# A change to a kernel

A Trainium2 kernel in raw Bass. Each change is traced through the code before it is run; then its result is given, and at the end why.

## The inputs

From the reference program:

~~~python
D_MODEL = 1024
BATCH = 1
SEQ = 512
DEPTH = 2
N_MIXERS = 2
N_RWKV = (DEPTH + N_MIXERS - 1) // N_MIXERS
N_MLA = DEPTH // N_MIXERS
NORM_EPS = 1e-6
RWKV_HEAD = 64
RWKV_HEADS = D_MODEL // RWKV_HEAD
DECAY_LORA = 64
ICLR_LORA = 64
VRES_LORA = 32
GATE_LORA = 160
GN_EPS = 64e-5
MLA_HEADS = 16
QK_NOPE = 64
QK_ROPE = 32
V_HEAD = 64
Q_LORA = 384
KV_LORA = 256
ROPE_THETA = 10000.0
Q_BLOCK = 128
N_EXPERTS = 16
EXPERT_FF = 1024
EC_CAPACITY = 2
kernel_name = 'hybrid_rwkv7_mla_ecmoe_encoder'
~~~

The reference program's inputs, by name, type and shape:

~~~text
x: float32 [1, 512, 1024]
positions: int32 [1, 512]
norm_mix_g: float32 [2, 1024]
norm_ffn_g: float32 [2, 1024]
rw_mu: float32 [1, 6, 1024]
rw_wr: float32 [1, 1024, 1024]
rw_wk: float32 [1, 1024, 1024]
rw_wv: float32 [1, 1024, 1024]
rw_wo: float32 [1, 1024, 1024]
rw_w0: float32 [1, 2, 1024]
rw_w1: float32 [1, 2, 1024, 64]
rw_w2: float32 [1, 2, 64, 1024]
rw_a0: float32 [1, 2, 1024]
rw_a1: float32 [1, 2, 1024, 64]
rw_a2: float32 [1, 2, 64, 1024]
rw_g1: float32 [1, 1024, 160]
rw_g2: float32 [1, 160, 1024]
rw_kk: float32 [1, 1024]
rw_ka: float32 [1, 1024]
rw_rk: float32 [1, 16, 64]
rw_gn_g: float32 [1, 1024]
rw_gn_b: float32 [1, 1024]
rw_v0: float32 [0, 1024]
rw_v1: float32 [0, 1024, 32]
rw_v2: float32 [0, 32, 1024]
mla_w_in: float32 [1, 1024, 672]
mla_q_norm_g: float32 [1, 384]
mla_kv_norm_g: float32 [1, 256]
mla_w_uq: float32 [1, 384, 1536]
mla_w_ukv: float32 [1, 256, 2048]
mla_q_head_g: float32 [1, 96]
mla_k_head_g: float32 [1, 96]
mla_w_o: float32 [1, 1024, 1024]
moe_router: float32 [2, 1024, 16]
moe_w_gate: float32 [2, 16, 1024, 1024]
moe_w_up: float32 [2, 16, 1024, 1024]
moe_w_down: float32 [2, 16, 1024, 1024]
~~~

## The kernel

This version passes the check below. Parts that the changes do not touch are left out, as marked.

~~~python
from contextlib import ExitStack
import numpy as np
import concourse.bass as bass
from concourse import mybir
F32 = mybir.dt.float32
I32 = mybir.dt.int32
ALU = mybir.AluOpType
ACT = mybir.ActivationFunctionType
AX = mybir.AxisListType.X
P = 128
D = 1024
S = 512
NT = S // P
ND = D // P
NORM_EPS = 1e-6
# ... lines 16 to 25 left out
NOPE = 64
ROPE = 32
VH = 64
QL = 384
KVL = 256
QK = NOPE + ROPE
HALF = ROPE // 2
THETA = 10000.0
NE = 16
FF = 1024
CAP = 2 * S // NE
NB = 8
RING = 10
CHUNK = ND * 512
CPP = 12
V_MU, V_KK, V_KA, V_W0, V_A0, V_GNG, V_GNB, V_RK, V_N = 0, 6, 7, 8, 10, 12, 13, 14, 15
class Jobs:
    def __init__(self, order, count=(0,) * NB):
        self.at, self.count = {}, list(count)
        for name, bank in order:
            self.count[bank] += 1
            self.at[name] = (bank, self.count[bank])
    def __getitem__(self, name):
        return self.at[name]
def trunk(nc, a):
    with ExitStack() as ctx:
        sem = lambda name: ctx.enter_context(nc.semaphore(name))
        sb = lambda name, shape, dt=F32: ctx.enter_context(nc.sbuf_tensor(name, shape, dt))
        ARENA = 51 * 1024
        arena = sb("arena", [P, ARENA])
        ident = sb("ident", [P, P])
        small = sb("small", [P, 640])
        small_at = [0]
        def tiny(n):
            o = small_at[0]
            small_at[0] += n
            assert small_at[0] <= 640
            return small[:, o:o + n]
        def place(start):
            at = [start]
            def take(*shape):
                n = int(np.prod(shape))
                v = arena[:, at[0]:at[0] + n]
                at[0] += n
                assert at[0] <= ARENA, at[0]
                if len(shape) > 1:
                    names = "abcde"[:len(shape)]
                    v = v.rearrange(f"p ({' '.join(names)}) -> p {' '.join(names)}",
                                    **{c: s for c, s in zip(names, shape)})
                return v
            take.at = at
            return take
        banks06 = ctx.enter_context(nc.psum_tensor("banks06", [P, 6 * 512], F32))
        ps = [banks06[:, b * 512:(b + 1) * 512] for b in range(6)]
        ps += [ctx.enter_context(nc.psum_tensor(f"bank{b}", [P, 512], F32)) for b in range(6, NB)]
        KEPT = 7
        RING0 = ARENA - KEPT * CHUNK
# ... lines 83 to 85 left out
        x_sb = common(NT, D)
        h_tok = common(NT, D)
        hT = common(ND, S)
        AFTER_H = common.at[0]
        ring += [four(hT.rearrange("p k s -> p (k s)")), four(h_tok.rearrange("p t d -> p (t d)")), four(arena[:, RING0 - CHUNK:RING0])]
        pre = place(AFTER_H)
        gain_row = pre(D)
# ... lines 93 to 145 left out
        cols = tiny(V_N * ND)
# ... lines 147 to 153 left out
        mhalf = tiny(16)
        table = tiny(1)
        ssum = tiny(4)
        rstd4 = tiny(4)
# ... lines 158 to 187 left out
        token_i = fin(NT).bitcast(I32)
        assert fin.at[0] <= RING0 - ND * NE
        router_sb = arena[:, RING0 - ND * NE:RING0].rearrange("p (k n) -> p k n", k=ND)
# ... lines 191 to 208 stand in the diff
        cos8, sin8 = mla(NT * 2, HALF), mla(NT * 2, HALF)
        ang, red, rnd = mla(NT, HALF), mla(NT, HALF), mla(NT, HALF)
        freq = mla(HALF)
# ... lines 212 to 223 stand in the diff
        nmx = tiny(8)
        lsum = tiny(8)
        linv = tiny(8)
        rmax = tiny(NT)
        rsum_t = tiny(NT)
        full = [sem(f"bank_full{b}") for b in range(NB)]
        free = [sem(f"bank_free{b}") for b in range(NB)]
        sq_ready = sem("squares_summed")
        rstd_ready = sem("rstd_ready")
        h_ready = sem("h_ready")
# ... lines 234 to 241 left out
        ksq_ready = sem("ksq_ready")
# ... lines 243 to 262 left out
        slot_ready = sem("slot_ready")
        iota_ready = sem("iota_ready")
        pick_ready = sem("pick_ready")
# ... lines 266 to 271 stand in the diff
        red_ready = sem("angles_reduced")
        trig_ready = sem("trig_ready")
        freq_ready = sem("freq_ready")
        krstd_ready = sem("krstd_ready")
        k_ready = sem("k_ready")
        qksq_ready = sem("qksq_ready")
        qkss_ready = sem("qkss_ready")
        qkrstd_ready = sem("qkrstd_ready")
        qk_ready = sem("qk_ready")
        max_ready = sem("max_ready")
        prob_ready = sem("prob_ready")
        banks = full + free
        norm_sems = banks + [sq_ready, rstd_ready, h_ready]
        start_sems = [sq_ready, rstd_ready, h_ready, consts_ready, mix_ready, shift_ready, diff_ready, scaled_ready, mixg_ready, gate_ready]
        prep_sems = banks + [cols_ready, ksq_ready, knorm_clamped, knorm_root, cum_ready, exps_ready, operands_ready]
        y_sems = [ycen_ready, ysq_ready, yvar_ready, yrstd_ready, ynorm_ready, ydone_ready]
# ... lines 288 to 295 stand in the diff
        go = {e: sem(f"go_{e}") for e in ("pe", "act", "dve", "sp")}
        ld_x = [sem(f"ld_x_tile{t}") for t in range(NT)]
        ld_x2 = sem("ld_x2")
        ld_gain = [sem(f"ld_gain{n}") for n in range(4)]
# ... lines 300 to 311 left out
        ld_mla = sem("ld_mla")
        ld_pair2 = sem("ld_pair2")
# ... lines 314 to 322 left out
        def meet(eng, name):
            eng.drain().then_inc(arrive_sp if name == "sp" else arrive, 1)
            eng.wait_ge(go[name], 1)
            eng.sem_clear(go[name])
        def meet_pool(pool, used, names=("pe", "act", "dve")):
            pool.drain()
            pool.wait_ge(arrive, 3)
            pool.sem_clear(arrive)
            if "sp" in names:
                pool.wait_ge(arrive_sp, 1)
                pool.sem_clear(arrive_sp)
            numbers = sorted(s.num for s in used)
            while numbers:
                n = 1
                while n < len(numbers) and numbers[n] == numbers[0] + n:
                    n += 1
                pool.sem_clear(range(numbers[0], numbers[0] + n))
                numbers = numbers[n:]
            for n in names:
                pool.sem_inc(go[n], 1)
        def open_job(pe, jobs, name):
            b, n = jobs[name]
            if n > 1:
                pe.wait_ge(free[b], n - 1)
            return ps[b]
        def job_full(eng, jobs, name):
            b, n = jobs[name]
            eng.wait_ge(full[b], n)
            return ps[b]
# ... lines 352 to 388 stand in the diff
            nc.gpsimd.iota(jj[:, 0:P], [[1, P]], base=0, channel_multiplier=0)
            nc.gpsimd.memset(tw, 1.0)
            pool.drain()
# ... lines 392 to 434 left out
        order = []
# ... lines 436 to 459 left out
        order = [("cols", 4)]
# ... lines 461 to 477 left out
        def prep_pe(pe, piece, jb, u):
# ... lines 479 to 481 left out
            if piece[0] == "kn":
                b = open_job(pe, jb, ("kn", u))
                pe.wait_ge(ksq_ready, u + 1)
                nc.tensor.matmul(b[:, :], head_ones, kraw, start=True, stop=True).then_inc(full[jb[("kn", u)][0]], 1)
            if piece[0] == "wa":
                d = piece[1]
                for kind, w, src, q in (("w", w2_sl, lora_w, half[d]), ("a", a2_sl, lora_a, half[1 - d])):
                    b = open_job(pe, jb, (f"{kind}{d}", u))
                    nc.tensor.matmul(b[:, :], w[q, :], src[q, :], start=True, stop=True).then_inc(full[jb[(f"{kind}{d}", u)][0]], 1)
        def prep_act(act, piece, jb, u):
            if piece[0] == "r":
                b = job_full(act, jb, ("r", u))
                nc.scalar.copy(rT, b[:, :]).then_inc(free[jb[("r", u)][0]], 1)
            if piece[0] == "k":
                b = job_full(act, jb, ("k", u))
                act.wait_ge(cols_ready, u + 1)
                nc.scalar.activation(kraw, b[:, :], ACT.Square, scale=pc[:, V_KK:V_KK + 1]).then_inc(ksq_ready, 1)
                nc.scalar.copy(kT, b[:, :]).then_inc(free[jb[("k", u)][0]], 1)
# ... lines 500 to 502 left out
            if piece[0] == "wa":
# ... lines 504 to 508 left out
                for kind, dst, hc in (("w", tw, d), ("a", ta, 2 + d)):
                    b = job_full(act, jb, (f"{kind}{d}", u))
                    nc.scalar.activation(dst, b[:, :], ACT.Tanh, bias=half_col[:, hc:hc + 1], scale=0.5).then_inc(free[jb[(f"{kind}{d}", u)][0]], 1)
# ... lines 512 to 577 left out
        def start_pe(pe):
            pe.wait_ge(ld_vec, 16 * 8)
            b = open_job(pe, pj, "cols")
            nc.tensor.transpose(b[:, 0:V_N * ND], vec_rows[0:V_N * ND, :], ident[0:V_N * ND, 0:V_N * ND]).then_inc(full[pj["cols"][0]], 1)
# ... lines 582 to 669 left out
            nc.vector.tensor_copy(cols, b[:, 0:V_N * ND]).then_inc(free[pj["cols"][0]], 1)
# ... lines 671 to 674 left out
                nc.vector.tensor_copy(hT[:, 4:8, t * P:(t + 1) * P], b[:, :].rearrange("p (k s) -> p k s", k=4)).then_inc(free[pj[("tr", t, 1)][0]], 1)
# ... lines 676 to 948 left out
        def y_feature(act, bank, n, pair):
            act.wait_ge(full[bank], n)
            nc.scalar.activation(ytok_flat, ps[bank][:, :], ACT.Identity, bias=cols[:, bass.ds(pair + V_GNB * ND, 1)],
                                 scale=cols[:, bass.ds(pair + V_GNG * ND, 1)]).then_inc(free[bank], 1)
# ... lines 953 to 955 left out
        def pairs_act(act):
            for u in range(NPAIR):
# ... lines 958 to 1004 left out
                for n in range(NCH - 1):
# ... lines 1006 to 1010 left out
                    last = nc.scalar.activation(states[:, 1, n + 1, :], ps[rj[("N", 1, u)][0]][:, token(c)], ACT.Identity,
                                                scale=end_dec[u % 2][:, 1, c:c + 1])
# ... lines 1013 to 1154 left out
        order = []
# ... lines 1156 to 1161 left out
        def out_pe(pe, n):
# ... lines 1163 to 1171 left out
            def turn_x(t):
                pe.wait_ge(x_ready, t + 1)
                for i in range(2):
                    b = open_job(pe, oj, ("tr", t, i))
                    for k in range(4):
                        last = nc.tensor.transpose(b[:, tile(k)], x_sb[:, t, tile(4 * i + k)], ident[:, :])
                    last.then_inc(full[4 + i], 1)
# ... lines 1179 to 1303 left out
        def load_gain(sp, n):
            layer, which = divmod(n, 2)
            g = a[("norm_mix_g", "norm_ffn_g")[which]][layer:layer + 1, :]
            sp.dma_start(gain_row, g.to_broadcast([P, D])).then_inc(ld_gain[n], 16)
# ... lines 1308 to 1328 left out
            nc.vector.tensor_copy(workT[0:NE, :], b[0:NE, :]).then_inc(free[oj["at"][0]], 1)
# ... lines 1330 to 1349 left out
        def picks(dve, first):
            for gated in range(2):
                for t in range(NT):
                    for e in range(2):
                        o = slice(e * CAP, (e + 1) * CAP)
                        at = slot[:, t, first + e:first + e + 1]
# ... lines 1356 to 1360 left out
        PAIRS = NE // 2
        COMB = [7, 5, 6, 7, 5, 6, 7, 5]
        order = []
# ... lines 1364 to 1368 left out
        xjs = [Jobs(order, oj.count) for oj in ojs]
# ... lines 1370 to 1374 left out
        def arrived(pe, layer, g, k):
# ... lines 1376 to 1380 left out
            elif k == 0:
                pe.wait_ge(ld_chunk[s], (whole_chunks(s, g + 1) + whole_chunks(s, CPP * PAIRS) * layer) * 16)
# ... lines 1383 to 1402 left out
        def moe_pe(pe, layer):
# ... lines 1404 to 1406 left out
            for i in range(PAIRS):
# ... lines 1408 to 1422 left out
                def down(e, h):
                    chunk_into(("down", i, e), 8 + 2 * e + h, hidT[e][:, 4 * h:4 * h + 4, :])
# ... lines 1425 to 1456 left out
        def moe_act(act, layer):
            xj = xjs[layer]
            for i in range(PAIRS):
                for z in range(2):
                    b = job_full(act, xj, ("x", i, z))
                    nc.scalar.copy(xeT[:, 4 * z:4 * z + 4, :].rearrange("p k s -> p (k s)"), b[:, :]).then_inc(free[z], 1)
                for e in range(2):
# ... lines 1464 to 1466 left out
                    nc.scalar.activation(th, b[:, :], ACT.Tanh, scale=0.5).then_inc(tanh_ready, 1)
# ... lines 1468 to 1484 left out
        def moe_dve(dve, layer):
# ... lines 1486 to 1490 left out
            for i in range(PAIRS):
                b = job_full(dve, xj, ("comb", i))
                nc.vector.tensor_copy(combT, b[:, :]).then_inc(free[2], 1)
                for e in range(2):
                    dve.wait_ge(tanh_ready, 2 * i + e + 1)
                    nc.vector.scalar_tensor_tensor(th, th, 1.0, ps[3][:, :], ALU.add, ALU.mult).then_inc(free[3], 1)
# ... lines 1497 to 1524 left out
        def chunk_read(sp, layer, g):
            xj = xjs[layer]
            i, c = divmod(g, CPP)
            if c % 2:
                name = (("gate", i, 0), ("up", i, 0), ("gate", i, 1), ("up", i, 1), ("down", i, 0), ("down", i, 1))[c // 2]
                sp.wait_ge(full[xj[name][0]], xj[name][1])
            else:
                sp.wait_ge(chunk_used[layer], i * (CPP // 2) + c // 2 + 1)
        def load_experts(sp, layer):
# ... lines 1534 to 1538 left out
            for t in range(NT):
# ... lines 1540 to 1545 left out
                sp.dma_start(rows[:, t, :], h_tok[:, t, :]).then_inc(h_stored[layer], 16)
# ... lines 1547 to 1553 left out
            sp.wait_ge(ld_rows[layer], 16)
            load_chunk(sp, layer, KEPT + 2)
            for g in range(RING, CPP * PAIRS):
# ... lines 1557 to 1614 stand in the diff
            nc.vector.tensor_tensor(red, pos_f.unsqueeze(2).to_broadcast([P, NT, HALF]), freq.unsqueeze(1).to_broadcast([P, NT, HALF]), ALU.mult)
            dve.drain()
            nc.vector.tensor_scalar(rnd, red, float(1.0 / (2.0 * np.pi)), 12582912.0, ALU.mult, ALU.add)
# ... lines 1618 to 1624 left out
            for c in (c1, c2, c3):
                nc.vector.scalar_tensor_tensor(red, rnd, -float(c), red, ALU.mult, ALU.add)
                dve.drain()
            nc.vector.tensor_scalar(red, red, 3.1415925, -3.1415925, ALU.min, ALU.max)
            dve.drain()
# ... lines 1630 to 1645 stand in the diff
            dve.drain()
            nc.vector.tensor_reduce(krope_ss, k_rope, AX, ALU.add)
            dve.drain()
            nc.vector.tensor_tensor(k_rope, raw, head_gain[:, 1, NOPE:].unsqueeze(1).to_broadcast([P, NT, ROPE]), ALU.mult)
# ... lines 1650 to 1655 stand in the diff
        def number(names):
            return Jobs([(x, n % NB) for n, x in enumerate(names)])
        names = []
        for u in range(NPAIR):
            kv_, q_, tk_, tq_ = prep_names(u) if u < NPAIR - 1 else ([], [], [], [])
# ... lines 1661 to 1671 stand in the diff
                    for j in range(n):
                        last = nc.tensor.matmul(b[:, y * width:(y + 1) * width], cT[:, n0 + j, t * P:(t + 1) * P], w[:, j, :],
                                                start=(j == 0), stop=(j == n - 1))
                last.then_inc(full[jobs[(kind, u, z)][0]], 1)
        def turn_heads(pe, jobs, kind, u, tok):
            for h in range(2):
                b = open_job(pe, jobs, (kind, u, h))
                for t in range(NT):
                    last = nc.tensor.transpose(b[0:QK, t * P:(t + 1) * P], tok[:, 2 * t + h, :], ident[:, :])
                last.then_inc(full[jobs[(kind, u, h)][0]], 1)
        def keys_act(act, jobs, u, v):
            if u > 0:
                act.wait_ge(full[jobs[("Tk", u - 1, 1)][0]], jobs[("Tk", u - 1, 1)][1])
# ... lines 1685 to 1691 stand in the diff
            if u > 0:
                act.wait_ge(full[jobs[("Tq", u - 1, 1)][0]], jobs[("Tq", u - 1, 1)][1])
            for z in range(2):
                b = job_full(act, jobs, ("q", u, z))
                nc.scalar.activation(q_sq[:, 4 * z:4 * z + 4, :].rearrange("p g c -> p (g c)"), b[:, 0:4 * QK], ACT.Square).then_inc(qksq_ready, 1)
                nc.scalar.copy(q_tok[:, 4 * z:4 * z + 4, :].rearrange("p g c -> p (g c)"), b[:, 0:4 * QK]).then_inc(free[jobs[("q", u, z)][0]], 1)
        def turned_act(act, jobs, kind, u, dst, col):
            b = job_full(act, jobs, (kind, u, 0))
            nc.scalar.activation(dst[0:QK, :], b[0:QK, :], ACT.Identity, scale=gain_cols[0:QK, col:col + 1]).then_inc(free[jobs[(kind, u, 0)][0]], 1)
        def turned_dve(dve, jobs, kind, u, dst, col):
# ... lines 1702 to 1708 stand in the diff
                                    krope_ss.unsqueeze(2).to_broadcast([P, NT, 2]), ALU.add).then_inc(qkss_ready, 1)
        def keys_scale_dve(dve, jobs, u):
            job_read(dve, jobs, ("kv", u, 1))
            dve.wait_ge(krstd_ready, u + 1)
            nc.vector.tensor_tensor(k_tok[:, :, 0:NOPE], k_tok[:, :, 0:NOPE], krstd.unsqueeze(2).to_broadcast([P, 8, NOPE]), ALU.mult)
            for h in range(2):
                nc.vector.tensor_tensor(k_tok[:, :, NOPE:].rearrange("p (t h) c -> p t h c", h=2)[:, :, h, :], k_rope,
                                        krstd.rearrange("p (t h) -> p t h", h=2)[:, :, h:h + 1].to_broadcast([P, NT, ROPE]), ALU.mult)
            dve.drain().then_inc(k_ready, 1)
        def keys_pool(pool, u):
            pool.wait_ge(qkss_ready, 2 * u + 1)
            nc.gpsimd.tensor_scalar(kss, kss, 1.0 / QK, NORM_EPS, ALU.mult, ALU.add)
            pool.drain()
            nc.gpsimd.tensor_tensor(krstd, kss, mhalf[:, 0:8], ALU.pow).then_inc(krstd_ready, 1)
# ... lines 1723 to 1729 left out
        def queries_dve(dve, jobs, u):
            dve.wait_ge(qksq_ready, 2 * u + 2)
            nc.vector.tensor_reduce(qss, q_sq, AX, ALU.add).then_inc(qkss_ready, 1)
            job_read(dve, jobs, ("q", u, 1))
            x = q_tok[:, :, NOPE:]
            nc.vector.tensor_tensor(x, x, head_gain[:, 0, NOPE:].unsqueeze(1).to_broadcast([P, 8, ROPE]), ALU.mult)
            dve.drain()
            rotate(dve, x, rtmp, cos8, sin8)
            dve.drain().then_inc(qk_ready, 1)
        def queries_pool(pool, u, parity):
            pool.wait_ge(qkss_ready, 2 * u + 2)
            nc.gpsimd.tensor_scalar(qss, qss, 1.0 / QK, NORM_EPS, ALU.mult, ALU.add)
            pool.drain()
            nc.gpsimd.tensor_tensor(q_scale[parity], qss, mhalf[:, 0:8], ALU.pow)
            pool.drain()
# ... lines 1745 to 1768 stand in the diff
        def attn_pe(pe):
            for u in range(NPAIR):
                more = u < NPAIR - 1
                if u > 0:
                    job_read(pe, aj, ("Tk", u - 1, 0))
                    job_read(pe, aj, ("Tk", u - 1, 1))
                for h in range(2):
# ... lines 1776 to 1781 left out
                    if h == 0 and more:
                        pe.wait_ge(ld_pair2, (u + 2) * 32)
# ... lines 1784 to 1786 left out
                for h in range(2):
# ... lines 1788 to 1793 left out
                    if h == 0 and more:
                        pe.wait_ge(k_ready, u + 1)
# ... lines 1796 to 1803 left out
                if more:
                    pe.wait_ge(qk_ready, u + 1)
                    turn_heads(pe, aj, "Tq", u, q_tok)
        def attn_act(act):
            for u in range(NPAIR):
                more = u < NPAIR - 1
                for h in range(2):
                    if u > 0:
                        act.wait_ge(full[aj[("PT", u - 1, h, NT - 1)][0]], aj[("PT", u - 1, h, NT - 1)][1])
                    for t in range(NT):
# ... lines 1814 to 1816 left out
                        nc.scalar.activation(prob[h][:, t, :], b[:, :], ACT.Exp, bias=nmx[:, n:n + 1],
                                             scale=q_scale[u % 2][:, 2 * t + h:2 * t + h + 1], accum_out=lsum[:, n:n + 1])
# ... lines 1819 to 1823 left out
                for h in range(2):
                    for t in (0, 2):
                        b = job_full(act, aj, ("PT", u, h, t))
                        nc.scalar.copy(probT[h][:, t, :], b[:, :]).then_inc(free[aj[("PT", u, h, t)][0]], 1)
# ... lines 1828 to 1830 left out
                nc.scalar.copy(hT[:, u, :], b[:, :]).then_inc(free[aj[("o", u)][0]], 1)
# ... lines 1832 to 1837 left out
        def attn_dve(dve):
            for u in range(NPAIR):
                more = u < NPAIR - 1
                def row_max(h):
                    for z in range(2):
# ... lines 1843 to 1845 left out
                        if h == 0 and z == 0 and u > 0:
                            dve.wait_ge(qkrstd_ready, u)
# ... lines 1848 to 1862 left out
                def rows_turned(h):
                    for t in (1, 3):
                        b = job_full(dve, aj, ("PT", u, h, t))
                        nc.vector.tensor_copy(probT[h][:, t, :], b[:, :]).then_inc(free[aj[("PT", u, h, t)][0]], 1)
# ... lines 1867 to 1881 left out
        def attn_loads(sp, pair):
            sp.dma_start(wq_sl, a["mla_w_uq"][0].rearrange("(k p) n -> p k n", p=P)[:, :, bass.ds(pair * (2 * QK), 2 * QK)]).then_inc(ld_pair2, 16)
            sp.dma_start(wkv_sl, a["mla_w_ukv"][0].rearrange("(k p) n -> p k n", p=P)[:, :, bass.ds(pair * (2 * (NOPE + VH)), 2 * (NOPE + VH))]).then_inc(ld_pair2, 16)
        @block.gpsimd
        def _(pool):
# ... lines 1887 to 1889 left out
            nc.gpsimd.affine_select(out=ident[:, :], in_=ident[:, :], compare_op=ALU.not_equal, fill=1.0,
                                    base=0, pattern=[[-1, P]], channel_multiplier=1)
            everyone = ("pe", "act", "dve", "sp")
            meet_pool(pool, [])
            start_pool(pool)
            meet_pool(pool, start_sems + prep_sems, everyone)
            pairs_pool(pool)
# ... lines 1897 to 1914 stand in the diff
            start_pe(pe)
            meet(pe, "pe")
# ... lines 1917 to 1934 stand in the diff
            start_act(act)
            meet(act, "act")
            pairs_act(act)
# ... lines 1938 to 1955 stand in the diff
            start_dve(dve)
            meet(dve, "dve")
            pairs_dve(dve)
# ... lines 1959 to 1976 stand in the diff
            load_gain(sp, 0)
            rows = [(V_MU, a["rw_mu"][0].rearrange("g (k p) -> (g k) p", p=P), 6), (V_KK, a["rw_kk"][0].rearrange("(k p) -> k p", p=P), 1),
                    (V_KA, a["rw_ka"][0].rearrange("(k p) -> k p", p=P), 1), (V_W0, a["rw_w0"][0].rearrange("g (k p) -> (g k) p", p=P), 2),
                    (V_A0, a["rw_a0"][0].rearrange("g (k p) -> (g k) p", p=P), 2), (V_GNG, a["rw_gn_g"][0].rearrange("(k p) -> k p", p=P), 1),
                    (V_GNB, a["rw_gn_b"][0].rearrange("(k p) -> k p", p=P), 1), (V_RK, a["rw_rk"][0].rearrange("(k u) j -> k (u j)", u=2), 1)]
            for at, src, n in rows:
                sp.dma_start(vec_rows[at * ND:(at + n) * ND, :], src).then_inc(ld_vec, 16)
            for dst, w, swap in ((w1_sb, "rw_w1", 0), (a1_sb, "rw_a1", 1)):
                for e in range(2):
                    sp.dma_start(dst[:, :, half[e ^ swap]], a[w][0, e].rearrange("(k p) n -> p k n", p=P)).then_inc(ld_lora, 16)
            for lo, hi in ((0, GATE // 2), (GATE // 2, GATE)):
                sp.dma_start(g1_sb[:, :, lo:hi], a["rw_g1"][0].rearrange("(k p) n -> p k n", p=P)[:, :, lo:hi]).then_inc(ld_lora, 16)
            sp.wait_ge(h_ready, NT)
# ... lines 1990 to 2009 left out
            sp.wait_ge(ld_gate, 16 * 2 * NPAIR)
            job_full(sp, rj, ("y", 1, NPAIR - 1))
            load_x(sp, [ld_x2] * NT)
# ... lines 2013 to 2030 stand in the diff
            attn_loads(sp, 1)
            for u in range(NPAIR - 2):
                sp.wait_ge(full[aj[("q", u, 1)][0]], aj[("q", u, 1)][1])
                attn_loads(sp, u + 2)
            meet(sp, "sp")
            sp.wait_ge(ld_pair2, 32 * NPAIR)
# ... lines 2037 to 2039 left out
            for t in range(NT):
                job_read(sp, xjs[1], ("add", PAIRS - 1, 2 * t + 1))
                sp.dma_start(o[:, t, :], x_sb[:, t, :]).then_inc(stored, 16)
# ... lines 2043 to 2047 left out
def kernel(**inputs):
# ... lines 2049 to 2052 left out
    for name in _INS:
        arrays[f"in_{name}"] = np.ascontiguousarray(inputs[name])
        args[name] = nc.dram_tensor(f"in_{name}", arrays[f"in_{name}"].shape, mybir.dt.from_np(arrays[f"in_{name}"].dtype),
                                    kind="ExternalInput").ap()
# ... lines 2057 to 2060 left out
~~~

## The check

Each version is built for the chip and then run in the instruction-level simulator with its race detector on. The run must end, and the outputs must be finite and agree with the reference within bounds. A version can fail by a data race, a semaphore race, a deadlock, NaN or inf, wrong values, a read of memory that it has not written, or a refusal by the build. The simulator fills memory that was never written with NaN and refuses most reads of bytes that still belong to an earlier tile.

## Change 1, to the kernel above

~~~diff
--- before.py
+++ after.py
@@ -191,18 +191,10 @@
         hbuf = place(NT * D)
         prob = [hbuf(NT, S) for _ in range(2)]
         inp = place(AFTER_H + D)
-        win_sb = inp(ND, QL + KVL + ROPE)
         c_tok = inp(NT, QL + KVL + ROPE)
-        mla = place(AFTER_H + D + ND * D)
+        mla = place(RING0 - CHUNK)
         assert inp.at[0] <= mla.at[0]
-        cT = mla((QL + KVL) // P, S)
-        wq_sl = mla(QL // P, 2 * QK)
-        wkv_sl = mla(KVL // P, 2 * (NOPE + VH))
-        q_tok, k_tok = mla(NT * 2, QK), mla(NT * 2, QK)
-        q_sq, k_sq = mla(NT * 2, QK), mla(NT * 2, NOPE)
-        v_tok = [mla(NT, 2, VH) for _ in range(2)]
-        qkT = [[mla(S) for _ in range(2)] for _ in range(2)]
-        probT = [mla(NT, S) for _ in range(2)]
+        win_sb = mla(ND, QL + KVL + ROPE)
         norm_rows = mla(P)
         head_gain = mla(2, QK)
         k_rope = mla(NT, ROPE)
@@ -212,12 +204,21 @@
         pos_f = mla(NT)
         pos_i = mla(NT).bitcast(I32)
         rtmp = [mla(NT * 2, HALF) for _ in range(4)]
+        wq_sl = mla(QL // P, 2 * QK)
+        wkv_sl = mla(KVL // P, 2 * (NOPE + VH))
+        assert mla.at[0] <= RING0 + CHUNK
+        cT = mla((QL + KVL) // P, S)
+        q_tok, k_tok = mla(NT * 2, QK), mla(NT * 2, QK)
+        q_sq, k_sq = mla(NT * 2, QK), mla(NT * 2, NOPE)
+        v_tok = [mla(NT, 2, VH) for _ in range(2)]
+        qkT = [[mla(S) for _ in range(2)] for _ in range(2)]
+        probT = [mla(NT, S) for _ in range(2)]
         gain_cols = tiny(2)
         krope_ss = tiny(NT)
         kss, krstd, qss = tiny(8), tiny(8), tiny(8)
         q_scale = [tiny(8) for _ in range(2)]
         q_scale_neg = [tiny(8) for _ in range(2)]
-        norm_cols = tiny(8)
+        norm_cols = tiny(QL // P + KVL // P + ND)
         ss_c = tiny(8)
         rstd_c = tiny(8)
         mx = tiny(8)
@@ -266,6 +267,10 @@
         gate_picked = sem("gate_picked")
         tanh_ready = sem("tanh_ready")
         hid_ready = sem("hid_ready")
+        x_squared = sem("x_squared")
+        x_rstd = sem("x_rstd")
+        rope_ready = sem("rope_ready")
+        keysq_ready = sem("keysq_ready")
         css_ready = sem("css_ready")
         crstd_ready = sem("crstd_ready")
         cnorm_ready = sem("cnorm_ready")
@@ -288,8 +293,8 @@
         pairs_sems = prep_sems + y_sems + [blocks_ready, keys_added, corrections_added, parts_added] + chain_ready + state_ready
         route_sems = banks + [sq_ready, rstd_ready, h_ready, x_ready, router_ready, logit_ready, exp_ready, aff_ready, slot_ready, iota_ready]
         moe_sems = banks + [gate_picked, pick_ready, tanh_ready, hid_ready]
-        mla_in_sems = banks + [css_ready, crstd_ready, cnorm_ready, red_ready, trig_ready, freq_ready]
-        heads_sems = banks + [ksq_ready, qkss_ready, krstd_ready, k_ready, qksq_ready, qkrstd_ready, qk_ready]
+        mla_in_sems = banks + [x_squared, x_rstd, rope_ready, css_ready, crstd_ready, cnorm_ready, red_ready, trig_ready, freq_ready]
+        heads_sems = banks + [keysq_ready, qkss_ready, krstd_ready, k_ready, qksq_ready, qkrstd_ready, qk_ready]
         attn_sems = heads_sems + [max_ready, prob_ready]
         arrive = sem("arrive")
         arrive_sp = sem("arrive_sp")
@@ -352,37 +357,8 @@
         def job_read(eng, jobs, name):
             b, n = jobs[name]
             eng.wait_ge(free[b], n)
-        norm_jobs = Jobs([(k, k) for k in range(ND)])
         def by_row(v):
             return v.rearrange("p (q k) -> p q k", k=4)
-        def norm_act(act):
-            for t in range(NT):
-                nc.scalar.activation(h_tok[:, t, :], x_sb[:, t, :], ACT.Square,
-                                     accum_out=ssum[:, t:t + 1]).then_inc(sq_ready, 1)
-            for k in range(0, ND, 2):
-                b = job_full(act, norm_jobs, k)
-                nc.scalar.copy(hT[:, k, :], b[:, :]).then_inc(free[norm_jobs[k][0]], 1)
-        def norm_pool(pool):
-            pool.wait_ge(sq_ready, NT)
-            nc.gpsimd.tensor_scalar(ssum, ssum, 1.0 / D, NORM_EPS, ALU.mult, ALU.add)
-            pool.drain()
-            nc.gpsimd.tensor_tensor(rstd4, ssum, mhalf[:, 0:4], ALU.pow).then_inc(rstd_ready, 1)
-        def norm_dve(dve, n):
-            dve.wait_ge(ld_gain[n], 16)
-            dve.wait_ge(rstd_ready, 1)
-            for t in range(NT):
-                nc.vector.scalar_tensor_tensor(h_tok[:, t, :], x_sb[:, t, :], rstd4[:, t:t + 1], gain_row,
-                                               ALU.mult, ALU.mult).then_inc(h_ready, 1)
-            for k in range(1, ND, 2):
-                b = job_full(dve, norm_jobs, k)
-                nc.vector.tensor_copy(hT[:, k, :], b[:, :]).then_inc(free[norm_jobs[k][0]], 1)
-        def norm_pe(pe):
-            pe.wait_ge(h_ready, NT)
-            for k in range(ND):
-                b = open_job(pe, norm_jobs, k)
-                for t in range(NT):
-                    last = nc.tensor.transpose(b[:, t * P:(t + 1) * P], h_tok[:, t, k * P:(k + 1) * P], ident[:, :])
-                last.then_inc(full[norm_jobs[k][0]], 1)
         ii, jj = cs.bitcast(I32), cx.bitcast(I32)
         def masks_pool(pool):
             nc.gpsimd.iota(ii[:, 0:P], [[0, P]], base=0, channel_multiplier=1)
@@ -1557,58 +1533,128 @@
                 if g not in PIECES:
                     chunk_read(sp, layer, g - RING)
                 load_chunk(sp, layer, g)
-        CB = [(t, z) for t in range(NT) for z in range(2)]
         NC = (QL + KVL) // P
-        mj = Jobs([(x, n) for n, x in enumerate(CB)] + [("cols", 0)] + [(("cT", j), j + 1) for j in range(NC)])
+        WIN = QL + KVL + ROPE
+        order = [("cols", 7)] + [(("tr", 0, i), i) for i in range(2)] + [(("tr", 1, i), 2 + i) for i in range(2)]
+        order += [(("c", 0, 0), 4), (("c", 0, 1), 6), (("tr", 2, 0), 0), (("tr", 2, 1), 1), (("c", 1, 0), 5), (("c", 1, 1), 6)]
+        order += [(("cT", 0, 0), 7), (("cT", 0, 1), 0), (("tr", 3, 0), 2), (("tr", 3, 1), 3), (("c", 2, 0), 4), (("c", 2, 1), 6)]
+        order += [(("cT", 1, 0), 7), (("cT", 1, 1), 0), (("c", 3, 0), 5), (("c", 3, 1), 6)]
+        order += [(("kv", 0, 0), 1), (("cT", 2, 0), 7), (("cT", 2, 1), 0), (("q", 0, 0), 2), (("cT", 3, 0), 7), (("cT", 3, 1), 0)]
+        order += [(("kv", 0, 1), 3), (("q", 0, 1), 4), (("Tk", 0, 0), 5), (("Tk", 0, 1), 6), (("Tq", 0, 0), 1), (("Tq", 0, 1), 2)]
+        mj = Jobs(order, xjs[0].count)
+        by_block = lambda b: b[:, :].rearrange("p (k s) -> p k s", k=4)
         def mla_in_pe(pe):
+            def turn_x(t):
+                job_read(pe, xjs[0], ("add", PAIRS - 1, 2 * t + 1))
+                for i in range(2):
+                    b = open_job(pe, mj, ("tr", t, i))
+                    for k in range(4):
+                        last = nc.tensor.transpose(b[:, tile(k)], x_sb[:, t, tile(4 * i + k)], ident[:, :])
+                    last.then_inc(full[mj[("tr", t, i)][0]], 1)
+            def down(t):
+                for i in range(2):
+                    job_read(pe, mj, ("tr", t, i))
+                for z, (lo, hi) in enumerate(((0, 512), (512, WIN))):
+                    b = open_job(pe, mj, ("c", t, z))
+                    for k in range(ND):
+                        last = nc.tensor.matmul(b[:, 0:hi - lo], hT[:, k, tile(t)], win_sb[:, k, lo:hi], start=(k == 0), stop=(k == ND - 1))
+                    last.then_inc(full[mj[("c", t, z)][0]], 1)
+            def turn_c(t):
+                pe.wait_ge(cnorm_ready, t + 1)
+                for i, js in enumerate((range(4), range(4, NC))):
+                    b = open_job(pe, mj, ("cT", t, i))
+                    for n, j in enumerate(js):
+                        last = nc.tensor.transpose(b[:, tile(n)], c_tok[:, t, tile(j)], ident[:, :])
+                    last.then_inc(full[mj[("cT", t, i)][0]], 1)
+            def heads(kind, z):
+                for t in (2 * z, 2 * z + 1):
+                    for i in range(2):
+                        job_read(pe, mj, ("cT", t, i))
+                project_heads(pe, mj, kind, 0, (z,))
+            pe.wait_ge(ld_mla, 16 * 8)
+            b = open_job(pe, mj, "cols")
+            nc.tensor.transpose(b[:, 0:NC + ND], norm_rows[0:NC + ND, :], ident[0:NC + ND, 0:NC + ND]).then_inc(full[mj["cols"][0]], 1)
+            turn_x(0)
+            turn_x(1)
             pe.wait_ge(ld_win, 16)
-            for t, z in CB:
-                w = 512 if z == 0 else QL + KVL + ROPE - 512
-                b = open_job(pe, mj, (t, z))
-                for k in range(ND):
-                    last = nc.tensor.matmul(b[:, 0:w], hT[:, k, t * P:(t + 1) * P], win_sb[:, k, z * 512:z * 512 + w],
-                                            start=(k == 0), stop=(k == ND - 1))
-                last.then_inc(full[mj[(t, z)][0]], 1)
-            pe.wait_ge(ld_mla, 16 * 7)
-            b = open_job(pe, mj, "cols")
-            nc.tensor.transpose(b[:, 0:NC], norm_rows[0:NC, :], ident[0:NC, 0:NC]).then_inc(full[0], 1)
-            pe.wait_ge(cnorm_ready, 1)
-            for j in range(NC):
-                b = open_job(pe, mj, ("cT", j))
-                for t in range(NT):
-                    last = nc.tensor.transpose(b[:, t * P:(t + 1) * P], c_tok[:, t, j * P:(j + 1) * P], ident[:, :])
-                last.then_inc(full[j + 1], 1)
+            down(0)
+            turn_x(2)
+            down(1)
+            turn_c(0)
+            turn_x(3)
+            down(2)
+            turn_c(1)
+            down(3)
+            pe.wait_ge(ld_pair2, 32)
+            heads("kv", 0)
+            turn_c(2)
+            heads("q", 0)
+            turn_c(3)
+            heads("kv", 1)
+            heads("q", 1)
         def mla_in_act(act):
-            for t, z in CB:
-                w = 512 if z == 0 else QL + KVL + ROPE - 512
-                b = job_full(act, mj, (t, z))
-                nc.scalar.copy(c_tok[:, t, z * 512:z * 512 + w], b[:, 0:w]).then_inc(free[mj[(t, z)][0]], 1)
-            act.drain()
             for t in range(NT):
+                job_read(act, xjs[0], ("add", PAIRS - 1, 2 * t + 1))
+                nc.scalar.activation(h_tok[:, t, :], x_sb[:, t, :], ACT.Square, accum_out=ssum[:, t:t + 1]).then_inc(x_squared, 1)
+            for t in range(NT):
+                act.wait_ge(x_rstd, t + 1)
+                for z, (lo, hi) in enumerate(((0, 512), (512, WIN))):
+                    b = job_full(act, mj, ("c", t, z))
+                    nc.scalar.activation(c_tok[:, t, lo:hi], b[:, 0:hi - lo], ACT.Copy, scale=rstd4[:, t:t + 1]).then_inc(free[mj[("c", t, z)][0]], 1)
+                act.drain()
                 nc.scalar.activation(prob[0][:, t, 0:QL], c_tok[:, t, 0:QL], ACT.Square, accum_out=ss_c[:, t:t + 1])
                 nc.scalar.activation(prob[1][:, t, 0:KVL], c_tok[:, t, QL:QL + KVL], ACT.Square, accum_out=ss_c[:, NT + t:NT + t + 1])
-            act.drain().then_inc(css_ready, 1)
-            act.wait_ge(red_ready, 1)
-            nc.scalar.activation(sin8.rearrange("p (t h) f -> p t h f", h=2)[:, :, 0, :], red, ACT.Sin)
-            nc.scalar.activation(cos8.rearrange("p (t h) f -> p t h f", h=2)[:, :, 0, :], ang, ACT.Sin)
-            act.drain()
-            for v in (sin8, cos8):
-                w = v.rearrange("p (t h) f -> p t h f", h=2)
-                nc.scalar.copy(w[:, :, 1, :], w[:, :, 0, :])
-            act.drain().then_inc(trig_ready, 1)
+                act.drain().then_inc(css_ready, 1)
+                if t == 1:
+                    act.wait_ge(red_ready, 1)
+                    nc.scalar.activation(sin8.rearrange("p (t h) f -> p t h f", h=2)[:, :, 0, :], red, ACT.Sin)
+                    nc.scalar.activation(cos8.rearrange("p (t h) f -> p t h f", h=2)[:, :, 0, :], ang, ACT.Sin)
+                    act.drain()
+                    for v in (sin8, cos8):
+                        w = v.rearrange("p (t h) f -> p t h f", h=2)
+                        nc.scalar.copy(w[:, :, 1, :], w[:, :, 0, :])
+                    act.drain().then_inc(trig_ready, 1)
         def mla_in_pool(pool):
+            pool.wait_ge(ld_mla, 16 * 8)
             for n in range(HALF):
                 nc.gpsimd.memset(freq[:, n:n + 1], float(np.float32(THETA) ** np.float32(-2.0 * n / ROPE)))
-            pool.drain()
             nc.gpsimd.memset(gain_cols[NOPE:QK, :], 1.0)
             pool.drain().then_inc(freq_ready, 1)
-            pool.wait_ge(css_ready, 1)
-            nc.gpsimd.tensor_scalar(ss_c[:, 0:NT], ss_c[:, 0:NT], 1.0 / QL, NORM_EPS, ALU.mult, ALU.add)
-            nc.gpsimd.tensor_scalar(ss_c[:, NT:], ss_c[:, NT:], 1.0 / KVL, NORM_EPS, ALU.mult, ALU.add)
-            pool.drain()
-            nc.gpsimd.tensor_tensor(rstd_c, ss_c, mhalf[:, 0:8], ALU.pow).then_inc(crstd_ready, 1)
+            for t in range(NT):
+                pool.wait_ge(x_squared, t + 1)
+                nc.gpsimd.tensor_scalar(ssum[:, t:t + 1], ssum[:, t:t + 1], 1.0 / D, NORM_EPS, ALU.mult, ALU.add)
+                pool.drain()
+                nc.gpsimd.tensor_tensor(rstd4[:, t:t + 1], ssum[:, t:t + 1], mhalf[:, 0:1], ALU.pow).then_inc(x_rstd, 1)
+            for t in range(NT):
+                pool.wait_ge(css_ready, t + 1)
+                nc.gpsimd.tensor_scalar(ss_c[:, t:t + 1], ss_c[:, t:t + 1], 1.0 / QL, NORM_EPS, ALU.mult, ALU.add)
+                nc.gpsimd.tensor_scalar(ss_c[:, NT + t:NT + t + 1], ss_c[:, NT + t:NT + t + 1], 1.0 / KVL, NORM_EPS, ALU.mult, ALU.add)
+                pool.drain()
+                nc.gpsimd.tensor_tensor(rstd_c[:, t:t + 1], ss_c[:, t:t + 1], mhalf[:, 0:1], ALU.pow)
+                nc.gpsimd.tensor_tensor(rstd_c[:, NT + t:NT + t + 1], ss_c[:, NT + t:NT + t + 1], mhalf[:, 0:1], ALU.pow)
+                pool.drain().then_inc(crstd_ready, 1)
         def mla_in_dve(dve):
-            dve.wait_ge(ld_mla, 16 * 7)
+            def gained(name, dst, at, n):
+                b = job_full(dve, mj, name)
+                nc.vector.tensor_tensor(dst, b[:, 0:n * P].rearrange("p (k s) -> p k s", k=n), norm_cols[:, at:at + n].unsqueeze(2).to_broadcast([P, n, P]),
+                                        ALU.mult).then_inc(free[mj[name][0]], 1)
+            def turned_x(t):
+                for i in range(2):
+                    gained(("tr", t, i), hT[:, 4 * i:4 * i + 4, tile(t)], NC + 4 * i, 4)
+            def scaled_c(t):
+                dve.wait_ge(crstd_ready, t + 1)
+                for lo, hi, n in ((0, QL, t), (QL, QL + KVL, NT + t)):
+                    nc.vector.tensor_scalar(c_tok[:, t, lo:hi], c_tok[:, t, lo:hi], rstd_c[:, n:n + 1], None, ALU.mult)
+                dve.drain().then_inc(cnorm_ready, 1)
+            def turned_c(t):
+                gained(("cT", t, 0), cT[:, 0:4, tile(t)], 0, 4)
+                gained(("cT", t, 1), cT[:, 4:NC, tile(t)], 4, NC - 4)
+            b = job_full(dve, mj, "cols")
+            nc.vector.tensor_copy(norm_cols, b[:, 0:NC + ND]).then_inc(free[mj["cols"][0]], 1)
+            dve.drain()
+            turned_x(0)
+            turned_x(1)
+            dve.wait_ge(ld_mla, 16 * 8)
             nc.vector.tensor_copy(pos_f, pos_i)
             dve.wait_ge(freq_ready, 1)
             dve.drain()
@@ -1630,16 +1676,16 @@
             nc.vector.scalar_tensor_tensor(ang, red, -1.0, red, ALU.mult, ALU.max)
             dve.drain()
             nc.vector.tensor_scalar(ang, ang, -1.0, float(np.pi / 2), ALU.mult, ALU.add).then_inc(red_ready, 1)
-            job_full(dve, mj, "cols")
-            nc.vector.tensor_copy(norm_cols[:, 0:NC], ps[0][:, 0:NC])
-            dve.wait_ge(crstd_ready, 1)
-            for t in range(NT):
-                for lo, hi, s in ((0, QL, t), (QL, QL + KVL, NT + t)):
-                    nc.vector.tensor_scalar(c_tok[:, t, lo:hi], c_tok[:, t, lo:hi], rstd_c[:, s:s + 1], None, ALU.mult)
-            dve.drain().then_inc(cnorm_ready, 1)
-            for j in range(NC):
-                b = job_full(dve, mj, ("cT", j))
-                nc.vector.tensor_scalar(cT[:, j, :], b[:, :], norm_cols[:, j:j + 1], None, ALU.mult)
+            turned_x(2)
+            scaled_c(0)
+            turned_c(0)
+            turned_x(3)
+            scaled_c(1)
+            turned_c(1)
+            scaled_c(2)
+            turned_c(2)
+            scaled_c(3)
+            turned_c(3)
             dve.wait_ge(trig_ready, 1)
             raw = c_tok[:, :, QL + KVL:]
             nc.vector.tensor_tensor(k_rope, raw, raw, ALU.mult)
@@ -1650,6 +1696,7 @@
             dve.drain()
             rotate(dve, k_rope, [v[:, 0:NT, :] for v in rtmp], cos8.rearrange("p (t h) f -> p t h f", h=2)[:, :, 0, :],
                    sin8.rearrange("p (t h) f -> p t h f", h=2)[:, :, 0, :])
+            dve.drain().then_inc(rope_ready, 1)
         NQ, NKV = QL // P, KVL // P
         def prep_names(u):
             return [("kv", u, 0), ("kv", u, 1)], [("q", u, 0), ("q", u, 1)], [("Tk", u, 0), ("Tk", u, 1)], [("Tq", u, 0), ("Tq", u, 1)]
@@ -1661,11 +1708,10 @@
             names += [("S", u, 0, t) for t in range(NT)] + kv_ + [("S", u, 1, t) for t in range(NT)] + q_
             names += [("PT", u, 0, t) for t in range(NT)] + tk_ + [("PT", u, 1, t) for t in range(NT)] + [("o", u)] + tq_
         aj = number(names)
-        ij = number(sum(prep_names(0), []))
         SCALE = QK ** -0.5
-        def project_heads(pe, jobs, kind, u):
+        def project_heads(pe, jobs, kind, u, zs=(0, 1)):
             w, n0, n, width = (wq_sl, 0, NQ, 2 * QK) if kind == "q" else (wkv_sl, NQ, NKV, 2 * (NOPE + VH))
-            for z in range(2):
+            for z in zs:
                 b = open_job(pe, jobs, (kind, u, z))
                 for y in range(2):
                     t = 2 * z + y
@@ -1685,7 +1731,7 @@
             for z in range(2):
                 b = job_full(act, jobs, ("kv", u, z))
                 kv = b[:, :].rearrange("p (g c) -> p g c", g=4)
-                nc.scalar.activation(k_sq[:, 4 * z:4 * z + 4, :], kv[:, :, 0:NOPE], ACT.Square).then_inc(ksq_ready, 1)
+                nc.scalar.activation(k_sq[:, 4 * z:4 * z + 4, :], kv[:, :, 0:NOPE], ACT.Square).then_inc(keysq_ready, 1)
                 nc.scalar.copy(k_tok[:, 4 * z:4 * z + 4, 0:NOPE], kv[:, :, 0:NOPE])
                 nc.scalar.copy(v[:, 2 * z:2 * z + 2, :, :].rearrange("p t h v -> p (t h) v"), kv[:, :, NOPE:]).then_inc(free[jobs[("kv", u, z)][0]], 1)
         def queries_act(act, jobs, u):
@@ -1702,7 +1748,7 @@
             b = job_full(dve, jobs, (kind, u, 1))
             nc.vector.tensor_scalar(dst[0:QK, :], b[0:QK, :], gain_cols[0:QK, col:col + 1], None, ALU.mult).then_inc(free[jobs[(kind, u, 1)][0]], 1)
         def keys_sum_dve(dve, u):
-            dve.wait_ge(ksq_ready, 2 * u + 2)
+            dve.wait_ge(keysq_ready, 2 * u + 2)
             nc.vector.tensor_reduce(kss, k_sq, AX, ALU.add)
             dve.drain()
             nc.vector.tensor_tensor(kss.rearrange("p (t h) -> p t h", h=2), kss.rearrange("p (t h) -> p t h", h=2),
@@ -1745,24 +1791,21 @@
             nc.gpsimd.tensor_scalar(q_scale_neg[parity], q_scale[parity], -SCALE, None, ALU.mult)
             nc.gpsimd.tensor_scalar(q_scale[parity], q_scale[parity], SCALE, None, ALU.mult).then_inc(qkrstd_ready, 1)
         def attn_first_pe(pe):
-            pe.wait_ge(ld_pair2, 32)
-            project_heads(pe, ij, "kv", 0)
-            project_heads(pe, ij, "q", 0)
             pe.wait_ge(k_ready, 1)
-            turn_heads(pe, ij, "Tk", 0, k_tok)
+            turn_heads(pe, mj, "Tk", 0, k_tok)
             pe.wait_ge(qk_ready, 1)
-            turn_heads(pe, ij, "Tq", 0, q_tok)
+            turn_heads(pe, mj, "Tq", 0, q_tok)
         def attn_first_act(act):
-            keys_act(act, ij, 0, v_tok[0])
-            queries_act(act, ij, 0)
-            turned_act(act, ij, "Tk", 0, qkT[0][1], 1)
-            turned_act(act, ij, "Tq", 0, qkT[0][0], 0)
+            keys_act(act, mj, 0, v_tok[0])
+            queries_act(act, mj, 0)
+            turned_act(act, mj, "Tk", 0, qkT[0][1], 1)
+            turned_act(act, mj, "Tq", 0, qkT[0][0], 0)
         def attn_first_dve(dve):
             keys_sum_dve(dve, 0)
-            keys_scale_dve(dve, ij, 0)
-            queries_dve(dve, ij, 0)
-            turned_dve(dve, ij, "Tk", 0, qkT[1][1], 1)
-            turned_dve(dve, ij, "Tq", 0, qkT[1][0], 0)
+            keys_scale_dve(dve, mj, 0)
+            queries_dve(dve, mj, 0)
+            turned_dve(dve, mj, "Tk", 0, qkT[1][1], 1)
+            turned_dve(dve, mj, "Tq", 0, qkT[1][0], 0)
         def attn_first_pool(pool):
             keys_pool(pool, 0)
             queries_pool(pool, 0, 0)
@@ -1897,18 +1940,13 @@
             y_rstd(pool, NPAIR)
             for layer in range(2):
                 if layer == 1:
-                    norm_pool(pool)
-                    meet_pool(pool, norm_sems)
                     mla_in_pool(pool)
-                    meet_pool(pool, mla_in_sems, everyone)
                     attn_first_pool(pool)
-                    meet_pool(pool, heads_sems, everyone)
+                    meet_pool(pool, set(pairs_sems + route_sems + moe_sems + mla_in_sems + heads_sems), everyone)
                     attn_pool(pool)
                     meet_pool(pool, attn_sems, everyone)
                 out_pool(pool, layer)
                 moe_pool(pool, layer)
-                if layer == 0:
-                    meet_pool(pool, moe_sems + [x for x in route_sems + pairs_sems if x not in banks], everyone)
         @block.tensor
         def _(pe):
             meet(pe, "pe")
@@ -1917,18 +1955,13 @@
             pairs_pe(pe)
             for layer in range(2):
                 if layer == 1:
-                    norm_pe(pe)
-                    meet(pe, "pe")
                     mla_in_pe(pe)
-                    meet(pe, "pe")
                     attn_first_pe(pe)
                     meet(pe, "pe")
                     attn_pe(pe)
                     meet(pe, "pe")
                 out_pe(pe, layer)
                 moe_pe(pe, layer)
-                if layer == 0:
-                    meet(pe, "pe")
         @block.scalar
         def _(act):
             meet(act, "act")
@@ -1938,18 +1971,13 @@
             last_y_act(act)
             for layer in range(2):
                 if layer == 1:
-                    norm_act(act)
-                    meet(act, "act")
                     mla_in_act(act)
-                    meet(act, "act")
                     attn_first_act(act)
                     meet(act, "act")
                     attn_act(act)
                     meet(act, "act")
                 out_act(act, layer)
                 moe_act(act, layer)
-                if layer == 0:
-                    meet(act, "act")
         @block.vector
         def _(dve):
             meet(dve, "dve")
@@ -1959,18 +1987,13 @@
             last_y_dve(dve)
             for layer in range(2):
                 if layer == 1:
-                    norm_dve(dve, 2)
-                    meet(dve, "dve")
                     mla_in_dve(dve)
-                    meet(dve, "dve")
                     attn_first_dve(dve)
                     meet(dve, "dve")
                     attn_dve(dve)
                     meet(dve, "dve")
                 out_dve(dve, layer)
                 moe_dve(dve, layer)
-                if layer == 0:
-                    meet(dve, "dve")
         @block.sync
         def _(sp):
             load_x(sp, ld_x)
@@ -2013,18 +2036,18 @@
             load_gain(sp, 1)
             load_router(sp, 0)
             load_experts(sp, 0)
-            meet(sp, "sp")
-            load_gain(sp, 2)
+            for g in (CPP * PAIRS - 7, CPP * PAIRS - 6):
+                chunk_read(sp, 0, g)
+            for at, g in ((0, a["mla_q_norm_g"][0]), (QL // P, a["mla_kv_norm_g"][0]), (NC, a["norm_mix_g"][1])):
+                sp.dma_start(norm_rows[at:at + g.shape[0] // P, :], g.rearrange("(k p) -> k p", p=P)).then_inc(ld_mla, 16)
+            for z, g in enumerate(("mla_q_head_g", "mla_k_head_g")):
+                sp.dma_start(head_gain[:, z, :], a[g][0:1, :].to_broadcast([P, QK])).then_inc(ld_mla, 16)
+                sp.dma_start(gain_cols[0:NOPE, z:z + 1], a[g][0, 0:NOPE].rearrange("(p o) -> p o", o=1), allow_slow_non_contiguous=True).then_inc(ld_mla, 16)
+            sp.dma_start(pos_i, a["positions"][0].rearrange("(t p) -> p t", p=P), allow_slow_non_contiguous=True).then_inc(ld_mla, 16)
             sp.dma_start(win_sb, a["mla_w_in"][0].rearrange("(k p) n -> p k n", p=P)).then_inc(ld_win, 16)
-            sp.dma_start(norm_rows[0:QL // P, :], a["mla_q_norm_g"][0].rearrange("(k p) -> k p", p=P)).then_inc(ld_mla, 16)
-            sp.dma_start(norm_rows[QL // P:(QL + KVL) // P, :], a["mla_kv_norm_g"][0].rearrange("(k p) -> k p", p=P)).then_inc(ld_mla, 16)
-            sp.dma_start(head_gain[:, 0, :], a["mla_q_head_g"][0:1, :].to_broadcast([P, QK])).then_inc(ld_mla, 16)
-            sp.dma_start(head_gain[:, 1, :], a["mla_k_head_g"][0:1, :].to_broadcast([P, QK])).then_inc(ld_mla, 16)
-            sp.dma_start(pos_i, a["positions"][0].rearrange("(t p) -> p t", p=P), allow_slow_non_contiguous=True).then_inc(ld_mla, 16)
-            for z, g in enumerate(("mla_q_head_g", "mla_k_head_g")):
-                sp.dma_start(gain_cols[0:NOPE, z:z + 1], a[g][0, 0:NOPE].rearrange("(p o) -> p o", o=1), allow_slow_non_contiguous=True).then_inc(ld_mla, 16)
             attn_loads(sp, 0)
-            meet(sp, "sp")
+            job_full(sp, mj, ("cT", NT - 1, 1))
+            sp.wait_ge(rope_ready, 1)
             sp.dma_start(wo_sb, wo[1]).then_inc(ld_wo[1], 16)
             load_gain(sp, 3)
             meet(sp, "sp")
~~~

### Trace

1. Hunks in order.
- Layout: `mla` now starts at `RING0 - CHUNK`. `win_sb`, the small MLA inputs, `wq_sl` and `wkv_sl` come first, then `cT` to `probT`. `norm_cols` grows from 8 to 13 columns.
- New semaphores `x_squared`, `x_rstd`, `rope_ready`, `keysq_ready`, added to the clear lists.
- `norm_*` are removed, with their waits on `ld_gain[2]`, `sq_ready`, `rstd_ready`, `h_ready`.
- `mj` continues from `xjs[0].count` and absorbs the `ij` jobs. `mla_in_*` are rewritten per tile.
- `rope_ready` is raised after `rotate`, `project_heads` takes `zs`, and the keys use `keysq_ready`.
- Three meets are removed. One meet clears the union of the lists.
- SP waits on two ring chunks, issues 8 `ld_mla` loads, and gates `wo_sb` on `("cT", 3, 1)` and `rope_ready`.

2. Space, in fp32 elements. ARENA = 52224, CHUNK = 4096, RING0 = 52224 − 28672 = 23552, and `mla` starts at 19456.
- `win_sb` is 8·672 = 5376, ending at 24832. `norm_rows` ends at 24960, `head_gain` at 25152, `k_rope` at 25280, `cos8`/`sin8` at 25536, `ang`/`red`/`rnd` at 25728.
- `freq`, `pos_f` and `pos_i` end at 25752, `rtmp` at 26264, `wq_sl` (576) at 26840, `wkv_sl` (512) at 27352. The assert needs ≤ 27648 and holds.
- `cT` (2560) covers 27352 to 29912. The remainder, 768·3 + 512 + 1024 + 2048 + 4096, ends at 39896, below ARENA.
- With `x_sb` at 0, AFTER_H = 12288 and `c_tok` covers 13312 to 16000, below 19456. The origin of `common` is left out.
- `tiny` grows by 5. Four semaphores are added. The totals cannot be formed.

3. Do the early loads overwrite live expert weights? The ring has 10 slots. The last appended slot, 9, is `RING0 - CHUNK:RING0`. Slot 0 at RING0 and a slot of `g % RING` are assumed, since those lines are left out. There are 96 chunks. g = 89 is the last on slot 9 and g = 90 the last on slot 0, which are `CPP * PAIRS - 7` and `- 6`. g = 89 gives i = 7, c = 5, a wait on `full` of `("gate", 7, 1)`. g = 90 gives c = 6, `chunk_used >= 46`. All SP loads lie in 19456..27648, and both waits precede them. `router_sb` sits in slot 9 too, so it was dead before the experts used that slot.

4. Other overlaps with the ring. `hT` is slot 7 (last chunk 87) and `h_tok` slot 8 (chunk 88). Slots 1 to 5 hold chunks 91 to 95, under `cT` and its followers. Writes to `hT`, `cT` and `h_tok` follow `job_read(..., ("add", PAIRS - 1, 2 * t + 1))`, directly or through `full`. The last pair's add needs its down projections, which read chunks 92 to 95 last. The ring side closes.

5. Does `c_tok` cover live MoE buffers? ACT waits for all four add jobs before its first `c_tok` write. `x_sb[:, t, :]` also needs add `2t`. In `moe_dve` the add lines are left out. SP's final store uses the same single wait on `2 * t + 1`, which suggests that one engine releases both. This stays unproven.

6. Pool's writes. `freq` (25728) is in slot 0. `pool.wait_ge(ld_mla, 16 * 8)` stands before the memsets, and the loads follow SP's chunk waits. The count is 3 + 2·2 + 1 = 8 loads, 128, matching PE, Pool and DVE. Pool writes `gain_cols[64:96]` and the DMA writes `[0:64]`, which are disjoint. Each `ssum` column goes ACT → `x_squared` → Pool, drain, pow → `x_rstd`. The last earlier readers of `ssum` and `rstd4` belong to routing, which precedes every add job.

7. Bank releases. Every `mj` job with a later job on its bank needs a `free` increment. `cols` is freed by the DVE copy, `tr` and `cT` by `gained`, `c` by the ACT copy, `kv` and `q` by the last ACT copy, `Tk`/`Tq` by ACT (h = 0) and DVE (h = 1). Bank 0 runs tr00, tr20, cT01, cT11, cT21, cT31. Bank 6 runs c01, c11, c21, c31, Tk1. Bank 7 runs cols, cT00, cT10, cT20, cT30. PE issues these in `order`'s sequence. Two engines raise `free[6]`, but each increment depends on the previous job through `open_job`. The continuation from `xjs[0].count` needs every MoE job freed, which `xjs[1]` and `oj` chains do not print in full.

8. Can the queues block each other? PE: cols, tr0, tr1, down0 (DVE `turned_x(0)`), tr2, down1. down1's bank 6 needs ACT's c01 copy, which needs `x_rstd >= 1`, available after the squares. `turn_c(0)` needs `scaled_c(0)`, which DVE reaches after `turned_x(2)`, already issued by PE. ACT at t = 1 waits on `red_ready`, raised by DVE before `turned_x(2)`. down2 needs bank 6 from c11, copied before that wait. `turn_c(1)` needs `scaled_c(1)` after `turned_x(3)`, and tr3 precedes it on PE. down3 needs c21, which ACT reaches. `heads("kv", 0)` needs `turned_c(0)` and `(1)`. `turn_c(2)` and `(3)` need DVE's `cnorm_ready`, which needs Pool's `crstd_ready` and ACT's `css_ready`, and PE has issued down2 and down3 by then. q01 on bank 4 needs c20 freed. ACT's `keys_act` waits for kv01, which PE reaches without ACT releasing q00. Tk on banks 5 and 6, and Tq on banks 1 and 2, follow freed jobs. No cycle appears.

9. ACT's neighbours. The x squares write all of `h_tok`, at 4096..8192. `hbuf = place(NT * D)` puts `prob` on the same bytes: `prob[0]` at 4096..6144, `prob[1]` at 6144..8192. `prob[0][:, 0, 0:384]` overlaps `h_tok[:, 0]` and `prob[1][:, 0, 0:256]` overlaps `h_tok[:, 2]`. An `act.drain()` stands between them and covers all four squares. The scale `rstd4` is guarded by `x_rstd`. `ACT.Copy` with a pointer scale is new in the printed lines. The Trainium skill notes special operand handling for Copy without stating a refusal, so a build risk remains.

10. DVE's neighbours. `norm_cols` is copied, drained, then read as a broadcast second input beside one PSUM input, which is legal. `scaled_c(t)` writes `c_tok` after `crstd_ready`, itself after ACT's drained squares. `raw` is read after `scaled_c(3)`, hence after all ACT copies. `pos_f` lies in slot 0 and is written after `ld_mla`.

11. Values. `norm_rows` holds q gains in rows 0–2, kv gains in 3–4, mix gains in 5–12. `turned_x` uses columns 5+4i, per feature block k with the feature on the partition. rstd is applied per token after the matmul, which is linear and so equivalent. `cT` blocks 0–3 and 4 take columns 0–3 and 4.

12. Semaphores without the removed meets. `ksq_ready` still holds the pairs count, hence `keysq_ready`. The other heads semaphores start at 0 unless the omitted pairs code uses them. SP meets in layer 1: one after `load_gain(sp, 3)` and one after attention, matching Pool's two `everyone` meets there. The clear follows every engine's drain. `ld_pair2` is never cleared, and `attn_loads(sp, 1)` comes after the meet.

13. `wo_sb` and `gain_row`. The position of `wo_sb` is left out. It formerly shared the space after `AFTER_H + D` with `win_sb`, and it fits below RING0 − ... only by overlapping `c_tok` and at most 13312..21504, the head of `win_sb`. `full` of `("cT", 3, 1)` follows PE's last reads of both, and the Trainium skill's PSUM page states that matmuls complete in program order. `rope_ready` follows DVE's last `raw` read. `gain_row` has no layer-1 reader before `out_*`.

14. Weighing. No fault follows from the printed lines. The riskiest access is the `win_sb` load over ring slots 9 and 0 during the MoE tail, closed by the two `chunk_read(sp, 0, g)` waits. Residual risks are unfreed MoE jobs in omitted lines and the Copy form. The forecast is a pass.

Verdict before the run: it passes the check (chance of passing: 62 in 100).

### Result

The version failed with a data race.

~~~text
RaceCondition: Serialization hazard (Pool instruction with Q7 core 4 writing SBUF partitions 64-79 then Pool instruction with Q7 core 0 writing SBUF partitions 64-79): the earlier instruction is Pool instruction #210 and engine Pool is only synchronized with Pool instructions through #186 when the current instruction issues; two Q7 cores both reading, or both writing, the same 16 SBUF partitions at the same time can corrupt data and hang the Pool engine (seen on trn2 hardware). Make the Pool engine wait for the earlier instruction's completion before it issues the current one.
Earlier instruction:
I-422 :  PL Memset out=[dt.float32@arena_set+25743:[[52224, 128], [1, 1]]] mode=Const constant=960132947 
Current instruction:
I-423 :  PL Memset out=[dt.float32@small_set+41409:[[640, 32], [1, 2]]] mode=Const constant=1065353216 
~~~

## Trying a fix

The earlier instruction, #210, writes one column of `arena` on 128 partitions at 25743. By step 2 `freq` starts at 25728, so this is `freq[:, 15:16]`, the last memset of the loop. The current one writes two columns of `small` on 32 partitions: 41409 = 64·640 + 449, so it starts at partition 64 and is `gain_cols[NOPE:QK, :]`. Q7 cores count from an operand's start partition, so partitions 64-79 belong to core 4 in the first and core 0 in the second. Disjoint bytes do not help. The change removed the `pool.drain()` between them; the later drain comes too late. With both kept on Pool at these start partitions, a repair needs the earlier memsets complete before the `gain_cols` memset issues. Restoring that drain gives this once, outside the loop. Other printed Pool operands in `mla_in_pool` start at partition 0.

~~~diff
--- before.py
+++ after.py
@@ -1619,4 +1619,5 @@
             for n in range(HALF):
                 nc.gpsimd.memset(freq[:, n:n + 1], float(np.float32(THETA) ** np.float32(-2.0 * n / ROPE)))
+            pool.drain()
             nc.gpsimd.memset(gain_cols[NOPE:QK, :], 1.0)
             pool.drain().then_inc(freq_ready, 1)
~~~

The drain makes all earlier Pool work complete before the memset that starts at partition 64, and the existing drain before `freq_ready` covers the work after it. No semaphore count, bank order or space total changes, and the drain waits only on Pool's own work, so it adds no cycle. What remains is a second fault hidden behind this one: buffers in left-out lines under the early loads, or `ACT.Copy` with a pointer scale. A pass is likely. Chance of passing: 82 in 100.

The patched version passed the check.

The run confirms that the restored `pool.drain()` removes the reported hazard and that the rest of the change passes this check; the patched version was not run on a chip. The patch cures the fault with real ordering. It takes back one deleted line and gives up only the overlap of the `gain_cols` memset with the Pool writes before it. The printed lines show no other place to mend.

## Why change 1 failed

The message gives the deciding rule: two Q7 cores must not both read, or both write, the same 16 SBUF partitions at the same time. Here both write, and the bytes lie in different tensors. The Trainium skill's GPSIMD Engine Reference agrees that consecutive Pool instructions are no barrier between the cores. In the kernel before the change, a `pool.drain()` after the `freq` loop kept the two writes apart. The message reports corruption and hangs of the Pool engine on trn2.

The trace in hindsight. Step 1 summarised the hunk as "`mla_in_*` are rewritten per tile" and never listed the deleted `pool.drain()`. Step 6 visited the place but closed with "Pool writes `gain_cols[64:96]` and the DMA writes `[0:64]`, which are disjoint". It compared the memset with a DMA, not with its Pool neighbour. Step 14's "No fault follows from the printed lines" is therefore false.

Step 2's sums recount correctly. Step 3's "All SP loads lie in 19456..27648" is false for the two `gain_cols` loads, which land in `small`; its ring argument is unaffected. Step 4's "Slots 1 to 5" is too wide: under its own slot assumption, 27352 to 39896 touches slots 0 to 3. Step 13's range for `wo_sb` was a guess.

The trace named no second fault, and the run showed none. Its two residual risks, `ACT.Copy` with a pointer scale and the continuation from `xjs[0].count`, are unchanged in the patched version, which passed the check.

To carry over. When a rewrite drops a `pool.drain()` between two GpSimd instructions, compare their start partitions and partition ranges as well as their bytes. Where two Q7 cores would both read, or both write, the same 16 partitions, as here with start partitions 0 and 64, the earlier instruction must complete before the later one issues, even when the tensors differ.
